# A change to a kernel

A Trainium2 kernel in Tile. Each change is traced through the code before it is run; then its result is given, and at the end why.

## The inputs

From the reference program:

~~~python
D_MODEL = 1024
BATCH = 1
SEQ = 512
DEPTH = 1
N_MEM = 256
A_HEADS = 8
A_HEAD_DIM = 64
A_WIDTH = A_HEADS * A_HEAD_DIM
IDX_HEADS = 8
IDX_DIM = 64
TOPK_MAX = 256
Q_BLOCK = 128
CONV_WIDTH = 512
CONV_K = 3
X_HEADS = 4
X_HEAD_DIM = D_MODEL // X_HEADS
D_FF = 2816
ROPE_THETA = 10000.0
EPS = 1e-6
SPLITS = (A_WIDTH, A_HEAD_DIM, A_HEAD_DIM, IDX_HEADS * IDX_DIM, IDX_DIM, IDX_HEADS,
          CONV_WIDTH, CONV_WIDTH, CONV_WIDTH, D_MODEL, D_MODEL)
IN_WIDTH = (A_WIDTH + 2 * A_HEAD_DIM + IDX_HEADS * IDX_DIM + IDX_DIM + IDX_HEADS
            + 3 * CONV_WIDTH + 2 * D_MODEL)
GRID_W = 64
H_A = 8
QK_NOPE = 64
QK_ROPE = 32
V_DIM_A = 64
Q_LORA = 256
KV_LORA = 128
H_B = 8
KV_B = 2
HD_B = 64
D_FF_2 = 4 * D_MODEL
PLE_DIM = 256
IN_SPLITS = [Q_LORA, KV_LORA + QK_ROPE, H_B * HD_B, KV_B * HD_B, KV_B * HD_B, D_MODEL, D_MODEL]
D_IN = sum(IN_SPLITS)
_drawn_inputs = setup_inputs
def setup_inputs(seed=0):
    out = dict(first_inputs(seed))
    for name, value in second_inputs(seed + 1).items():
        if name != "x":
            out[name + "_2"] = value
    return out
def setup_inputs(seed=0):
    import zlib
    import numpy as np
    out = dict(_drawn_inputs(seed))
    spreads = {}
    factors = {'ffn2_pre_g': 3.014,
     'ffn2_post_g': 4.015,
     'g_mix_2': 7.441,
     'g_qa_2': 8.0,
     'g_kva_2': 8.0,
     'g_qn_2': 8.0,
     'g_kn_2': 8.0,
     'g_ple_2': 200.0,
     'g_mlp_2': 6.025,
     'p_2': 3.69,
     'w_ple_gate_2': 5.183,
     'w_ple_2': 3.689}
    for name, (base, spread) in spreads.items():
        noise = np.random.default_rng([zlib.crc32(name.encode()), seed]).standard_normal(out[name].shape)
        drawn = base * np.exp(spread * noise) if base else spread * noise
        out[name] = __import__('jax').numpy.asarray(drawn.astype(out[name].dtype))
    for name, factor in factors.items():
        out[name] = (out[name] * factor).astype(out[name].dtype)
    return out
~~~

## The kernel

This version passes the check below. Parts that the changes do not touch are left out, as marked.

~~~python
import inspect
from contextlib import ExitStack
import numpy as np
import concourse.bass as bass
import concourse.tile as tile
from concourse import mybir
from concourse.masks import make_identity
from concourse._compat import with_exitstack
F32 = mybir.dt.float32
F32R = mybir.dt.float32r
I32 = mybir.dt.int32
AF = mybir.ActivationFunctionType
OP = mybir.AluOpType
AX = mybir.AxisListType
PSUM = bass.MemoryType.PSUM
P = 128
D = 1024
KD = D // P
S = 512
NT = S // P
M = 256
FF = 2816
KF = FF // P
FF2 = 4096
KF2 = FF2 // P
H = 8
TOPK = 128
EPS = 1e-6
NEG = -3.0e38
TAKEN = -3.4e38
TAKEN_BELOW = -3.2e38
MAGIC = float(0x5F3759DF - (1 << 30) - (1 << 22))
ROOT = -0.5 / 3.375**2
GAINS = ["ffn1_pre_g", "ffn1_post_g", "mix_pre_g", "mix_post_g", "mem_g", "xattn_pre_g",
         "xattn_post_g", "ffn2_pre_g", "ffn2_post_g", "g_mix_2", "g_mlp_2", "g_ple_2", "g_final_2"]
G_COL = {n: KD * i for i, n in enumerate(GAINS)}
G_QA = KD * len(GAINS)
G_KVA = G_QA + 2
G_QN = G_KVA + 1
G_KN = G_QN + 2
G_CONV = G_KN + 2
G_ALL = G_CONV + 12
T_KK, T_QI, T_VW, T_QA, T_CONV, T_GB, T_GA = 0, 1, 5, 6, 10, 22, 30
U_QL, U_CKV, U_KPE, U_KB, U_VB, U_QB, U_GA, U_GB = 0, 2, 3, 4, 5, 6, 10, 18
A, B = slice(0, S // 2), slice(S // 2, S)
HALVES = (A, B)
ALL = slice(0, S)
AHEAD = 5
BANKS = {"mm": 2, "lg": 3, "tt": 2, "o": 1}
SLOTS = {"b": 32, "t": 8, "u": 5}
def width(tok):
    return tok.stop - tok.start
class Net:
    def __init__(self, ctx, tc, a):
        self.tc, self.nc, self.a = tc, tc.nc, a
        pool = lambda name, bufs, **k: ctx.enter_context(tc.tile_pool(name=name, bufs=bufs, **k))
        self.cp = pool("cp", 1)
        self.xp = pool("xp", 16)
        self.slots = {t: pool(t + "p", n) for t, n in SLOTS.items()}
        self.sp = pool("sp", 2)
        self.wr = pool("wr", 2)
        self.wh = pool("wh", 5)
        self.wl = pool("wl", 5)
        self.banks = {t: pool(t, n, space=PSUM) for t, n in BANKS.items()}
        self.turn = 0
        self.attending = False
        self.n = 0
        self.rest = []
        self.due = None
        self.second = self.nc.vector
        self.lead = self.nc.vector
    def nm(self, s):
        self.n += 1
        return f"{s}{self.n}"
    def slot(self, tag, shape=(P, S), dt=F32):
        return self.slots[tag].tile(list(shape), dt, tag=tag, name=self.nm(tag), padded_shape=[P, S])
    def tmp(self, shape=(P, S), dt=F32):
        return self.slot("t", shape, dt)
    def big(self, shape=(P, S), dt=F32R):
        return self.slot("b", shape, dt)
    def xt(self, shape=(P, S), dt=F32R):
        return self.xp.tile(list(shape), dt, tag="x", name=self.nm("x"), padded_shape=[P, S])
    def small(self, tag, shape, bufs=2):
        return self.sp.tile(list(shape), F32, tag=tag, name=self.nm(tag), bufs=bufs)
    def bank(self, tag):
        return self.banks[tag].tile([P, S], F32, tag=tag, name=self.nm(tag))
    def pm(self):
        self.turn += 1
        tags = ("mm",) if self.attending else ("mm", "lg")
        return self.bank(tags[self.turn % len(tags)])
    def pa(self):
        return self.bank("tt")
    def load(self, src, shape):
        nc = self.nc
        n = int(np.prod(shape[1:]))
        raw, hi, lo = (
            pool.tile([P, n], dt, tag=tag, name=self.nm(tag), padded_shape=[P, 8 * P])
            for pool, dt, tag in ((self.wr, F32, "wr"), (self.wh, F32R, "wh"), (self.wl, F32R, "wl")))
        names = " ".join(f"d{i}" for i in range(len(shape) - 1))
        view = lambda t: t.rearrange(f"p ({names}) -> p {names}", **{f"d{i}": v for i, v in enumerate(shape[1:])})
        nc.sync.dma_start(view(raw), src)
        nc.scalar.copy(hi, raw)
        self.second.tensor_tensor(lo, raw, hi.bitcast(F32), op=OP.subtract)
        return view(hi), view(lo)
    def weights(self, w, n, nk, k0=0, count=1):
        if count == 1:
            hi, lo = self.load(self.a[w][n, :, k0 : k0 + nk, :], [P, nk, P])
            return [[(hi[:, k, :], lo[:, k, :]) for k in range(nk)]]
        src = self.a[w][n : n + count, :, k0 : k0 + nk, :].rearrange("n p k c -> p n k c")
        hi, lo = self.load(src, [P, count, nk, P])
        return [[(hi[:, i, k, :], lo[:, i, k, :]) for k in range(nk)] for i in range(count)]
    def lead_weights(self, w, n, nk, k0=0, tag="b"):
        nc = self.nc
        raw = self.wr.tile([P, nk, P], F32, tag="wr", name=self.nm("wr"), padded_shape=[P, 8, P])
        src = self.a[w][n, :, k0 : k0 + nk, :]
        cuts = [0, 4, nk] if len(self.early) > 1 else [0, nk]
        for c, d in zip(cuts, cuts[1:]):
            nc.sync.dma_start(raw[:, c:d], src[:, c:d])
            go = self.early.pop(0) if self.early else None
            if go is not None:
                go()
        out = []
        for k in range(0, nk, 4):
            c = min(4, nk - k)
            hi, lo = (self.slot(tag, (P, c * P), F32R).rearrange("p (k c) -> p k c", c=P) for _ in range(2))
            nc.scalar.copy(hi, raw[:, k : k + c])
            self.lead.tensor_tensor(lo, raw[:, k : k + c], hi.bitcast(F32), op=OP.subtract)
            out += [(hi[:, i, :], lo[:, i, :]) for i in range(c)]
        return out
    def mm3(self, ps, a, b, first, last):
        mm = self.nc.tensor.matmul
        mm(ps, lhsT=a[0], rhs=b[0], start=first, stop=False)
        mm(ps, lhsT=a[0], rhs=b[1], start=False, stop=False)
        mm(ps, lhsT=a[1], rhs=b[0], start=False, stop=last)
    def lin(self, wt, xs, tok=ALL, bank=None):
        out = (bank or self.pm)()[:, : width(tok)]
        for k, x in enumerate(xs):
            self.mm3(out, wt[k], (x[0][:, tok], x[1][:, tok]), k == 0, k == len(xs) - 1)
        return out
    def begin(self, jobs, step, fill=()):
        first, second = step(A), step(B)
        wts = []
        for w, n, xs, k0, _ in jobs:
            wts.append(self.lead_weights(w, n, len(xs), k0, "b" if wts else "u"))
        todo = first["post"] + first["body"] + first["norm"][:1]
        for go in self.rest:
            if todo:
                todo.pop(0)()
            go()
        self.rest = []
        for do in todo:
            do()
        todo = (second["post"][:2] + first["norm"][1:2] + second["post"][2:] + first["norm"][2:]
                + second["body"] + second["norm"])
        def advance():
            if todo:
                todo.pop(0)()
        for go in fill:
            go()
            advance()
        for _ in range(3):
            advance()
        for tok, d in zip(HALVES, (first, second)):
            waiting = []
            for (_, _, xs, _, put), wt in zip(jobs, wts):
                waiting.append((put, self.lin(wt, xs, tok)))
                advance()
                if not any(do in todo for do in d["norm"]):
                    while waiting:
                        put, ps = waiting.pop(0)
                        put(ps, tok)
            while any(do in todo for do in d["norm"]):
                advance()
            for put, ps in waiting:
                put(ps, tok)
        for do in todo:
            do()
    def stream(self, jobs, tail=0):
        mid = len(jobs) - tail
        for w, n, xs, k0, put in jobs[:mid]:
            put(self.lin(self.weights(w, n, len(xs), k0)[0], xs), ALL)
        wts = [self.weights(w, n, len(xs), k0)[0] for w, n, xs, k0, _ in jobs[mid:]]
        for (_, _, xs, _, put), wt in zip(jobs[mid:], wts):
            put(self.lin(wt, xs, A), A)
            self.rest.append(lambda xs=xs, put=put, wt=wt: put(self.lin(wt, xs, B), B))
    def split(self, src, parts, scale=None):
        nc = self.nc
        hi, lo = parts
        if scale is None:
            nc.scalar.copy(hi, src)
            nc.vector.tensor_tensor(lo, src, hi.bitcast(F32), op=OP.subtract)
        else:
            nc.scalar.activation(hi, src, AF.Copy, scale=scale)
            nc.vector.scalar_tensor_tensor(lo, src, scale, hi.bitcast(F32), op0=OP.mult, op1=OP.subtract)
        return hi, lo
    def pair(self, shape=(P, S), alloc=None):
        alloc = alloc or self.big
        return alloc(shape), alloc(shape)
    def g(self, name, k):
        if name in self.half:
            return self.halfg[:, self.half[name] + k : self.half[name] + k + 1]
        c = (G_COL[name] if isinstance(name, str) else name) + k
        return self.gains[:, c : c + 1]
    def rsqrt(self, v, tag, bufs=2):
        nc = self.nc
        shape = list(v.shape)
        y = self.small(tag, shape, bufs)
        t = self.small(tag + "t", shape)
        with self.tc.high_priority():
            nc.vector.tensor_scalar(y.bitcast(I32), v.bitcast(I32), -0.5, MAGIC, op0=OP.mult, op1=OP.add)
            nc.vector.tensor_tensor(t, y, y, op=OP.mult)
            nc.vector.tensor_tensor(t, t, v, op=OP.mult)
            nc.vector.scalar_tensor_tensor(t, t, 5 / 3, t, op0=OP.add, op1=OP.mult)
            nc.vector.scalar_tensor_tensor(y, t, 5 / 4, y, op0=OP.add, op1=OP.mult)
            nc.vector.tensor_tensor(t, y, y, op=OP.mult)
            nc.vector.tensor_tensor(t, t, v, op=OP.mult)
            nc.vector.scalar_tensor_tensor(y, t, 2 / 3, y, op0=OP.add, op1=OP.mult)
        return y
    def sumsq(self, srcs, tag="sh"):
        nc = self.nc
        n = srcs[0].shape[-1]
        sq = []
        for x in srcs:
            t = self.tmp((P, n)) if n > S // 2 else self.sp.tile([P, n], F32, tag=tag, name=self.nm(tag), bufs=4)
            nc.scalar.activation(t, x, AF.Square)
            sq.append(t)
        sums = [sq[:4], sq[4:-1], sq[-1:]] if len(sq) == KD else [[t] for t in sq]
        for eng, ts in zip((nc.gpsimd, nc.vector, None), sums):
            for t in ts[1:]:
                eng.tensor_tensor(ts[0], ts[0], t, op=OP.add)
        return [ts[0] for ts in sums]
    def rstd(self, accs, size, tag="r", bufs=4):
        nc = self.nc
        t = accs[0].shape[-1] // P
        ps = self.pa()
        for i in range(t):
            for j, acc in enumerate(accs):
                nc.tensor.matmul(ps[:, i : i + 1], lhsT=acc[:, i * P : (i + 1) * P], rhs=self.ones,
                                 start=j == 0, stop=j == len(accs) - 1)
        v = self.small("v", [P, t])
        nc.vector.tensor_scalar(v, ps[:, :t], ROOT / size, ROOT * EPS, op0=OP.mult, op1=OP.add)
        return self.rsqrt(v, tag, bufs)
    def rows(self, r, out):
        nc = self.nc
        t = r.shape[-1]
        ps = self.pa()
        for i in range(t):
            nc.tensor.transpose(ps[:, i * P : (i + 1) * P], r[:, i : i + 1].to_broadcast([P, P]), self.ident)
        nc.scalar.copy(out, ps[:, : t * P])
        return out
    def rowtile(self, shape=(P, S)):
        return self.sp.tile(list(shape), F32, tag="rows", name=self.nm("rows"), bufs=3, padded_shape=[P, S])
    def enter(self, gain, more=None):
        nc, h, due = self.nc, self.h, self.due
        self.due = None
        xs = [self.pair(alloc=self.xt) for _ in range(KD)]
        r = self.rowtile()
        def step(tok):
            at = {}
            def squares_f():
                at["f"] = self.sumsq([t[:, tok] for t in due[0]], "sf")
            def rstd_f():
                at["f"] = self.rstd(at["f"], D)
            def rows_f():
                at["f"] = self.rows(at["f"], self.rowtile((P, width(tok))))
            def body():
                for k in range(KD):
                    if due is not None:
                        f = due[0][k][:, tok]
                        eng = nc.vector if k in (0, 3, 6) else nc.gpsimd
                        eng.tensor_tensor(f, f, at["f"], op=OP.mult)
                        nc.vector.scalar_tensor_tensor(
                            h[k][:, tok], f, self.g(due[1], k), h[k][:, tok], op0=OP.mult, op1=OP.add)
                    if gain is not None:
                        self.split(h[k][:, tok], [t[:, tok] for t in xs[k]], self.g(gain, k))
            def squares():
                at["h"] = self.sumsq([t[:, tok] for t in h], "sh")
            def rstd():
                at["h"] = self.rstd(at["h"], D)
            def rows():
                self.rows(at["h"], r[:, tok])
                if more is not None:
                    more(tok, r, at["h"])
            return {"post": [squares_f, rstd_f, rows_f] if due is not None else [], "body": [body],
                    "norm": [squares, rstd, rows] if gain is not None else []}
        return xs, r, step
    def leave(self, f, gain):
        self.due = f, gain
    def setup(self):
        nc, a = self.nc, self.a
        c = lambda name, shape, dt=F32: self.cp.tile(shape, dt, tag=name, name=name)
# ... lines 292 to 297 left out
        def some(tok, ks):
            for k in ks:
                nc.sync.dma_start(self.h[k][:, tok], a["x"][k][:, tok])
        self.early = [lambda: some(A, range(4)), lambda: some(A, range(4, KD)), None, None, lambda: some(B, range(KD))]
        self.ident = c("ident", [P, P])
        make_identity(nc, self.ident)
        self.halves = c("halves", [P, 2])
        nc.gpsimd.dma_start(self.halves, a["halves"])
        self.halfg = c("half", [P, 2 * KD])
        self.half = {}
        for j, n in enumerate(("ffn1_post_g", "ffn2_post_g")):
            g = self.gains[:, G_COL[n] : G_COL[n] + KD]
            nc.vector.tensor_scalar(self.halfg[:, j * KD : (j + 1) * KD], g, 0.5, None, op0=OP.mult)
            self.half[n] = j * KD
    def table(self, name, alloc=None):
        t = (alloc or self.big)((P, S), F32)
        self.nc.scalar.dma_start(t, self.a[name])
        return t
    def down(self, w, f, k0, xs, add, tail=0):
        nc = self.nc
        def put(n):
            def go(ps, tok):
                if add:
                    nc.vector.tensor_tensor(f[n][:, tok], f[n][:, tok], ps, op=OP.add)
                else:
                    nc.scalar.copy(f[n][:, tok], ps)
            return go
        self.stream([(w, n, xs, k0, put(n)) for n in range(KD)], tail=tail)
    def ffn(self, pre, post, w1, w3, w2):
        nc = self.nc
        xs, r, step = self.enter(pre)
        f = [self.big(dt=F32) for _ in range(KD)]
        def up(n):
            t1, t3, u = self.tmp(), self.tmp(), self.pair()
            def first(ps, tok):
                nc.vector.tensor_tensor(t1[:, tok], ps, r[:, tok], op=OP.mult)
                nc.scalar.activation(t1[:, tok], t1[:, tok], AF.Silu)
            def second(ps, tok):
                nc.vector.tensor_tensor(t3[:, tok], ps, r[:, tok], op=OP.mult)
                nc.gpsimd.tensor_tensor(t3[:, tok], t3[:, tok], t1[:, tok], op=OP.mult)
                self.split(t3[:, tok], [t[:, tok] for t in u])
            return u, [(w1, n, xs, 0, first), (w3, n, xs, 0, second)]
        c = 0
        for size in (6, 8, 8):
            us, jobs = [], []
            for n in range(c, c + size):
                u, j = up(n)
                us.append(u)
                jobs += j
            if c == 0:
                self.begin(jobs[:AHEAD], step)
                jobs = jobs[AHEAD:]
            self.stream(jobs)
            self.down(w2, f, c, us, c > 0, tail=AHEAD if c + size == KF else 0)
            c += size
        self.leave(f, post)
    def rotated(self, w, n, xs, cos, sin, g=None, squares=None):
        nc = self.nc
        x, y = self.tmp(), self.tmp()
        def put(ps, tok):
            if squares is not None:
                nc.scalar.activation(squares[:, tok], ps, AF.Square)
            for b in range(4):
                src = slice(32 * (b ^ 1), 32 * (b ^ 1) + 32)
                nc.scalar.activation(y[32 * b : 32 * b + 32, tok], ps[src], AF.Copy, scale=1.0 if g is None else g[src])
            if g is None:
                nc.vector.tensor_tensor(x[:, tok], ps, cos[:, tok], op=OP.mult)
            else:
                nc.vector.scalar_tensor_tensor(x[:, tok], ps, g, cos[:, tok], op0=OP.mult, op1=OP.mult)
            nc.gpsimd.tensor_tensor(y[:, tok], y[:, tok], sin[:, tok], op=OP.mult)
            nc.vector.tensor_tensor(x[:, tok], x[:, tok], y[:, tok], op=OP.add)
        return x, (w, n, xs, 0, put)
    def heads(self, x):
        nc = self.nc
        out = []
        for e in range(2):
            own, other = slice(64 * e, 64 * e + 64), slice(64 - 64 * e, 128 - 64 * e)
            t = self.big()
            nc.scalar.copy(t[own], x[own])
            nc.vector.tensor_tensor(t[other], x[own], t[own].bitcast(F32), op=OP.subtract)
            out.append(t)
        return out
    def keys(self, x, e):
        nc = self.nc
        own, other = slice(64 * e, 64 * e + 64), slice(64 - 64 * e, 128 - 64 * e)
        hh, ll = self.big(), self.big()
        nc.scalar.copy(hh[own], x[own])
        nc.scalar.copy(hh[other], x[own])
        for o in (own, other):
            nc.vector.tensor_tensor(ll[o], x[own], hh[own].bitcast(F32), op=OP.subtract)
        return hh, ll
    def logits(self, ps, q, e, i, keys, n):
        mm = self.nc.tensor.matmul
        own = slice(64 * e, 64 * e + 64)
        qs = slice(i * P, i * P + P)
        hh, ll = keys
        mm(ps[:, :n], lhsT=q[:, qs], rhs=hh[:, :n], start=True, stop=False)
        mm(ps[:, :n], lhsT=q[own, qs], rhs=ll[own, :n], start=False, stop=True)
    def softmax(self, ps, scale, n, bias=None):
        nc = self.nc
        p = self.tmp((P, n))
        m, nb, z = (self.small(t, [P, 1], 8) for t in ("sm_m", "sm_b", "sm_z"))
        src = ps[:, :n]
        if bias is not None:
            nc.vector.tensor_tensor_reduce(out=p, in0=src, in1=bias, op0=OP.add, op1=OP.max, scale=1.0, scalar=NEG, accum_out=m)
            src = p
        else:
            nc.vector.tensor_reduce(out=m, in_=src, axis=AX.X, op=OP.max)
        if isinstance(scale, float):
            nc.vector.tensor_scalar(nb, m, -scale, None, op0=OP.mult)
        else:
            nc.vector.scalar_tensor_tensor(nb, m, -1.0, scale, op0=OP.mult, op1=OP.mult)
        nc.scalar.activation(p, src, AF.Exp, bias=nb, scale=scale, accum_out=z)
        nc.vector.reciprocal(z, z)
        self.scale(p, p, z)
        return p
    def scale(self, out, src, z):
        self.nc.vector.tensor_scalar(out, src, z, None, op0=OP.mult)
    def turned(self, ps_, j):
        nc = self.nc
        ps = self.pa()
        n = P * len(ps_)
        for b, p in enumerate(ps_):
            nc.tensor.transpose(ps[:, b * P : b * P + P], p[:, j * P : j * P + P], self.ident)
        hi, lo = self.slot("u", (P, n), F32R), self.slot("u", (P, n), F32R)
        nc.scalar.copy(hi, ps[:, :n])
        nc.vector.tensor_tensor(lo, ps[:, :n], hi.bitcast(F32), op=OP.subtract)
        return hi, lo
    def pv(self, ps_, v):
        mm = self.nc.tensor.matmul
        o = self.bank("o")
        last = len(v) - 1
        for j, vj in enumerate(v):
            hi, lo = self.turned(ps_, j)
            mm(o, lhsT=vj, rhs=hi, start=j == 0, stop=False)
            mm(o, lhsT=vj, rhs=lo, start=False, stop=j == last)
        low = self.slot("u", (64, S))
        self.nc.scalar.copy(low, o[64:128])
        return o, low
    def group(self, i, g, q, keys, v, ot, n, soft):
        nc = self.nc
        ps = []
        for j in range(4):
            hd = 4 * g + j
            l = self.bank("lg")
            self.logits(l, q[hd], hd % 2, i, keys, n)
            ps.append(soft(l, hd))
        yield
        o, low = self.pv(ps, v[: n // P])
        for e in range(2):
            for c in range(2):
                b = slice((2 * c + e) * P, (2 * c + e + 1) * P)
                nc.vector.tensor_tensor(
                    ot[2 * g + c][64 * e : 64 * e + 64, i * P : i * P + P], o[0:64, b], low[:, b], op=OP.add)
    def overlapped(self, units):
        last = None
        for u, work in units:
            next(u)
            for go in work:
                go()
            if last is not None:
                for _ in last:
                    pass
            last = u
        for _ in last:
            pass
    def values(self, ps, n):
        nc = self.nc
        v = self.sp.tile([P, P], F32R, tag="v64", name=self.nm("v64"), bufs=8)
        nc.scalar.copy(v[:, 0:64], ps)
        nc.vector.tensor_tensor(v[:, 64:128], ps, v[:, 0:64].bitcast(F32), op=OP.subtract)
        return v
    def projection(self, w, n, xs, r, alloc=None, light=False):
        nc = self.nc
        t = (alloc or self.tmp)((P, S), F32)
        def put(ps, tok):
            if light:
                nc.scalar.copy(t[:, tok], ps)
                if r is not None:
                    nc.gpsimd.tensor_tensor(t[:, tok], t[:, tok], r[:, tok], op=OP.mult)
            else:
                nc.vector.tensor_tensor(t[:, tok], ps, r[:, tok], op=OP.mult)
        return t, (w, n, xs, 0, put)
    def project(self, *args, **kw):
        t, job = self.projection(*args, **kw)
        self.stream([job])
        return t
    def mix(self):
        nc, h = self.nc, self.h
        cos, sin, cm = self.table("cos1"), self.table("sin1"), self.table("causal")
        def more(tok, r, rs):
            for t in (cos, sin):
                nc.gpsimd.tensor_tensor(t[:, tok], t[:, tok], r[:, tok], op=OP.mult)
        xs, r, step = self.enter("mix_pre_g", more)
# ... lines 492 to 500 left out
        for x, _ in turns[1:]:
# ... lines 502 to 509 left out
        first = self.cp.tile([P, P], F32, tag="first", name="first")
        nc.gpsimd.tensor_copy(first, cm[:, 384:512])
        bias = [first]
# ... lines 513 to 560 left out
        def units():
            for i in range(NT):
                for g in range(2):
                    yield self.group(i, g, qa, ka, v, ot, (i + 1) * P,
                                     lambda l, hd: self.softmax(l, 0.125, (i + 1) * P, bias[i])), [lambda: next(more_b, None)]
        self.overlapped(units())
        for _ in more_b:
            pass
        for _ in more_a:
            pass
        self.attending = False
        self.branch(gb, "w_b_out", bz)
        merged = self.merge(gb, ga, "w_a_out", [self.split(t, self.pair(alloc=self.xt)) for t in ot])
        f = [self.big(dt=F32) for _ in range(KD)]
        self.memory_parts()
        self.down("w_out", f, 0, merged, False, tail=AHEAD)
        self.leave(f, "mix_post_g")
    def gates(self, w, n, xs, r, count):
        tiles = []
        def steps():
            late = []
            def tanh():
                t = late.pop(0)
                self.nc.scalar.activation(t, t, AF.Tanh, scale=0.5)
            for i in range(count):
                t, job = self.projection(w, n + i, xs, r, self.big, True)
                tiles.append(t)
                self.stream([job])
                late.append(t)
                if len(late) > 1:
                    tanh()
                yield
            while late:
                tanh()
                yield
        return tiles, steps()
    def branch(self, gates, w, xs, done=None):
        for n in range(KD):
            if n % 2 == 0:
                ws = self.weights(w, n, 4, 0, 2)
            self.nc.vector.scalar_tensor_tensor(gates[n], gates[n], 1.0, self.lin(ws[n % 2], xs), op0=OP.add, op1=OP.mult)
            if done is not None:
                done(n)
    def merge(self, ga, gb, w, xb):
        merged = []
        def done(n):
            self.nc.vector.tensor_tensor(ga[n], ga[n], gb[n], op=OP.add)
            merged.append(self.split(ga[n], self.pair(alloc=self.xt), 0.5))
        self.branch(gb, w, xb, done)
        return merged
    def memory_parts(self):
        m = []
        for k in range(KD):
            t = self.tmp((P, M))
            self.nc.scalar.dma_start(t, self.a["mem"][k])
            m.append(t)
        r = self.rows(self.rstd(self.sumsq(m), D), self.rowtile((P, M)))
        self.mem = []
        for k in range(KD):
            t = self.big((P, 2 * M)).rearrange("p (c m) -> p c m", c=2)
            self.nc.gpsimd.tensor_tensor(m[k], m[k], r, op=OP.mult)
            self.mem.append(self.split(m[k], (t[:, 0], t[:, 1]), self.g("mem_g", k)))
    def memory(self):
        a, xs = self.a, self.mem
        keys = [self.big((P, 2 * M)).rearrange("p (c m) -> p c m", c=2) for _ in range(KD)]
        vals = {(c, j): self.pair() for c in range(2) for j in range(2)}
        def key(n):
            self.split(self.lin(self.weights("xattn_w_k", n, KD)[0], xs, slice(0, M)), (keys[n][:, 0], keys[n][:, 1]))
        def value(c):
            ps = [self.pm() for _ in range(2)]
            for k in range(0, KD, 2):
                hi, lo = self.load(a["xattn_w_v"][c, :, k : k + 2, :], [P, 2, S])
                for kk in range(2):
                    for j in range(2):
                        x = tuple(part[:, j * P : j * P + P] for part in xs[k + kk])
                        self.mm3(ps[j], x, (hi[:, kk, :], lo[:, kk, :]), k + kk == 0, k + kk == KD - 1)
            for j in range(2):
                self.split(ps[j], vals[c, j])
        work = [lambda n=n: key(n) for n in range(KD)] + [lambda c=c: value(c) for c in range(2)]
        return [(t[:, 0], t[:, 1]) for t in keys], vals, work
    def cross(self):
        nc, h = self.nc, self.h
        xs, r, step = self.enter("xattn_pre_g")
        keys, vals, work = self.memory()
        self.begin([], step, work)
        self.attending = True
        os_ = []
        def head(hd):
            q = [self.split(self.project("xattn_w_q", 2 * hd + d, xs, r), self.pair()) for d in range(2)]
            ps = []
            for i in range(NT):
                l = self.bank("lg")
                for d in range(2):
                    qq = tuple(part[:, i * P : i * P + P] for part in q[d])
                    self.mm3(l[:, :M], qq, keys[2 * hd + d], d == 0, d == 1)
                ps.append(self.softmax(l, 0.0625, M))
            yield
            pt = [self.turned(ps, j) for j in range(2)]
            for d in range(2):
                o = self.bank("o" if d else "lg")
                c = (hd % 2) * M + d * P
                for j in range(2):
                    vv = tuple(part[:, c : c + P] for part in vals[hd // 2, j])
                    self.mm3(o, vv, pt[j], j == 0, j == 1)
                os_.append(self.split(o, self.pair()))
        self.overlapped((head(hd), ()) for hd in range(4))
        self.attending = False
        f = [self.big(dt=F32) for _ in range(KD)]
        self.down("xattn_w_o", f, 0, os_, False, tail=AHEAD)
        self.leave(f, "xattn_post_g")
    def mix2(self):
        nc, h, a = self.nc, self.h, self.a
        rc, rs_ = (self.table(n) for n in ("cos3", "sin3"))
        rt = self.small("rtok", [P, NT], 1)
        def more(tok, r, rs):
            i = tok.start // P
            nc.vector.tensor_copy(rt[:, i : i + NT // 2], rs)
        xs, r, step = self.enter("g_mix_2", more)
        w = "w_in_2"
        projs = [self.projection(w, n, xs, r) for n in (U_QL, U_QL + 1, U_CKV, U_KPE)]
        ql, (ck, kp) = [p[0] for p in projs[:2]], [p[0] for p in projs[2:]]
        vb, job = self.projection(w, U_VB, xs, r, self.big)
        self.begin([p[1] for p in projs] + [job], step)
        self.attending = True
        ga, more_a = self.gates(w, U_GA, xs, r, KD)
        gb, more_b = self.gates(w, U_GB, xs, r, KD)
        sca = self.small("sca", [P, NT], 1)
        sk = self.sumsq([ck])
        sk = self.sumsq([ck])
        qs = [self.split(ql[k], self.pair(), self.g(G_QA, k)) for k in range(2)]
        rk = self.rstd(sk, P)
        next(more_a)
        rk = self.rows(rk, self.rowtile())
        nc.vector.tensor_tensor(ck, ck, rk, op=OP.mult)
        cs = self.split(ck, self.pair(), self.g(G_KVA, 0))
        rq = self.rstd(self.sumsq(ql), 2 * P)
        nc.vector.tensor_scalar(sca, rq, float(np.float32(96 ** -0.5)), None, op0=OP.mult)
        next(more_a)
        t = self.tmp()
        nc.vector.tensor_tensor(t[64:96], kp[96:128], rs_[96:128], op=OP.mult)
        nc.vector.tensor_tensor(kp[64:96], kp[64:96], rc[64:96], op=OP.mult)
        nc.vector.tensor_tensor(kp[64:96], kp[64:96], t[64:96], op=OP.add)
        kt = []
        for j in range(2):
# ... lines 705 to 724 left out
        state = {}
        def prepare(hd):
            bank = None if hd else lambda: self.bank("lg")
            if hd % 4 == 0:
# ... lines 729 to 755 left out
        def head_factors(sq):
            ps = self.pm()
            for i in range(NT):
                nc.tensor.matmul(ps[:, 2 * i : 2 * i + 2], lhsT=sq[:, i * P : i * P + P], rhs=self.halves, start=True, stop=True)
            v = self.small("v2", [P, 2 * NT])
            nc.vector.tensor_tensor(two(v), two(ps[:, : 2 * NT]), wide(r2), op=OP.mult)
            nc.vector.tensor_scalar(v, v, ROOT, ROOT * EPS, op0=OP.mult, op1=OP.add)
            y = self.rsqrt(v, "rh", 6)
            nc.vector.tensor_tensor(two(y), two(y), wide(rt), op=OP.mult)
            return y
# ... lines 766 to 780 left out
        def second_values():
            for j in range(NT):
                ps = self.pm()
                nc.tensor.transpose(ps[:, :P], vb[:, j * P : j * P + P], self.ident)
                for e in range(2):
                    vbs[e].append(self.values(ps[:, 64 * e : 64 * e + 64], j))
        qb, scb = [], []
        def queries(t):
            sq = self.tmp()
            x, job = self.rotated(w, U_QB + t, xs, *rot, self.g(G_QN, 0), sq)
            self.stream([job])
            sc = self.small("scb", [P, 2 * NT], 4)
            nc.vector.tensor_scalar(sc, head_factors(sq), 0.125, None, op0=OP.mult)
            scb.append(sc)
            qb.extend(self.heads(x))
        gate_a, gate_b = (lambda more=more: next(more, None) for more in (more_a, more_b))
        work = [[gate_a], [gate_a], [gate_a], [gate_a], [second_keys], [gate_a, second_values],
                [lambda: queries(0)], [lambda: queries(1)],
                [lambda: queries(2)], [lambda: queries(3)]] + [[gate_b]] * 6
        ready = prepare(0)
        for _ in range(3):
            next(more_a)
        def head(hd, q, keys, va):
            ps = []
            for i in range(NT):
                l = self.bank("lg")
                tok = slice(i * P, i * P + P)
                self.mm3(l, (q[0][:, tok], q[1][:, tok]), keys, True, True)
                ps.append(self.softmax(l, sca[:, i : i + 1], S))
            yield
            o, low = self.pv(ps, [va[j][:, hd % 4, :] for j in range(NT)])
            own = slice(64 * (hd % 2), 64 * (hd % 2) + 64)
            nc.vector.tensor_tensor(oa[hd // 2][own], o[0:64], low, op=OP.add)
        ob = []
        def units():
            for hd in range(H):
                yield head(hd, *ready[hd]), work.pop(0)
                if hd % 2 and hd + 1 < H:
                    ready.extend(prepare(hd + 1))
            for _ in more_a:
                pass
            ob.extend(self.big(dt=F32) for _ in range(4))
            for g in range(2):
                for i in range(NT):
                    yield self.group(i, g, qb, kbs[g], vbs[g], ob, S,
                                     lambda l, hd: self.softmax(l, scb[hd // 2][:, 2 * i + hd % 2 : 2 * i + hd % 2 + 1], S)), work.pop(0)
        self.overlapped(units())
        for _ in more_b:
            pass
        self.attending = False
        xa = [self.split(t, self.pair(alloc=self.xt)) for t in oa]
        self.branch(ga, "w_oa_2", xa)
        merged = self.merge(ga, gb, "w_ob_2", [self.split(t, self.pair()) for t in ob])
        self.down("w_o_2", h, 0, merged, True, tail=AHEAD)
    def mlp(self):
        nc, h = self.nc, self.h
        xs, r, step = self.enter("g_mlp_2")
        def up(n):
            t, u = self.tmp(), self.pair()
            def put(ps, tok):
                nc.vector.tensor_tensor(t[:, tok], ps, r[:, tok], op=OP.mult)
                nc.vector.scalar_tensor_tensor(t[:, tok], t[:, tok], 0.0, t[:, tok], op0=OP.max, op1=OP.mult)
                self.split(t[:, tok], [p[:, tok] for p in u])
            return u, ("w_up_2", n, xs, 0, put)
        for c in range(0, KF2, 8):
            us = [up(n) for n in range(c, c + 8)]
            jobs = [j for _, j in us]
            if c == 0:
                self.begin(jobs[:AHEAD], step)
                jobs = jobs[AHEAD:]
            self.stream(jobs)
            if c + 8 == KF2:
                self.ple_parts()
            self.down("w_down_2", h, c, [u for u, _ in us], True, tail=AHEAD if c + 8 == KF2 else 0)
    def ple_parts(self):
        self.ps_ = []
        for k in range(2):
            t = self.tmp()
            self.nc.scalar.dma_start(t, self.a["p_2"][k])
            self.ps_.append(self.split(t, self.pair()))
    def ple(self):
        nc, h = self.nc, self.h
        xs, r, step = self.enter("g_ple_2")
        pl = [self.big(dt=F32) for _ in range(KD)]
        def given(n):
            for i, wt in enumerate(self.weights("w_ple_2", n, 2, 0, 4)):
                nc.scalar.copy(pl[n + i], self.lin(wt, self.ps_))
        def job(n):
            t = self.tmp()
            def put(ps, tok):
                nc.vector.tensor_tensor(t[:, tok], ps, r[:, tok], op=OP.mult)
                nc.scalar.activation(t[:, tok], t[:, tok], AF.Sigmoid)
                nc.vector.tensor_tensor(t[:, tok], t[:, tok], pl[n][:, tok], op=OP.mult)
                nc.vector.tensor_tensor(h[n][:, tok], h[n][:, tok], t[:, tok], op=OP.add)
            return ("w_ple_gate_2", n, xs, 0, put)
        jobs = [job(n) for n in range(KD)]
        self.begin(jobs[:4], step, [lambda n=n: given(n) for n in (0, 4)])
        self.stream(jobs[4:], tail=4)
    def final(self):
        nc, h = self.nc, self.h
        def step(tok):
            at = {}
            def squares():
                at["r"] = self.sumsq([t[:, tok] for t in h])
            def rstd():
                at["r"] = self.rstd(at["r"], D)
            def rows():
                n = width(tok)
                outs = [self.tmp((P, 2 * n)).rearrange("p (k t) -> p k t", k=2) for _ in range(KD // 2)]
                shared = {3: None, 5: None, 7: None}
                for k in shared:
                    shared[k] = outs[k // 2][:, k % 2]
                    nc.scalar.activation(shared[k], h[k][:, tok], AF.Copy, scale=self.g("g_final_2", k))
                r = self.rows(at["r"], self.rowtile((P, n)))
                for k in range(KD):
                    t = outs[k // 2]
                    if k in shared:
                        nc.gpsimd.tensor_tensor(t[:, k % 2], t[:, k % 2], r, op=OP.mult)
                    else:
                        nc.vector.scalar_tensor_tensor(
                            t[:, k % 2], h[k][:, tok], self.g("g_final_2", k), r, op0=OP.mult, op1=OP.mult)
                    if k % 2:
                        nc.sync.dma_start(self.a["out"][k - 1 : k + 1, :, tok].rearrange("k p t -> p k t"), t)
            return {"post": [squares, rstd, rows], "body": [], "norm": []}
        self.begin([], step)
@with_exitstack
def net_kernel(ctx: ExitStack, tc: tile.TileContext, a, upto=99):
    net = Net(ctx, tc, a)
    net.setup()
    steps = [
        lambda: net.ffn("ffn1_pre_g", "ffn1_post_g", "ffn1_w1", "ffn1_w3", "ffn1_w2"),
        net.mix,
        net.cross,
        lambda: net.ffn("ffn2_pre_g", "ffn2_post_g", "ffn2_w1", "ffn2_w3", "ffn2_w2"),
        net.mix2,
        net.mlp,
        net.ple,
# ... lines 918 to 926 left out
def _tiles(w, cols=None):
    w = np.asarray(w)
    if cols is not None:
        w = w[:, cols]
    k, n = w.shape
    return np.ascontiguousarray(w.reshape(k // P, P, n // P, P).transpose(2, 1, 0, 3))
def _feature_major(x):
    x = np.asarray(x)
    t, d = x.shape
    return np.ascontiguousarray(x.T.reshape(d // P, P, t))
def _columns_1():
    r = np.arange
    q_a, k_a, v_a, q_i, k_i, w_i = r(0, 512), r(512, 576), r(576, 640), r(640, 1152), r(1152, 1216), r(1216, 1224)
    gate_b, gate_c, conv_in = r(1224, 1736), r(1736, 2248), r(2248, 2760)
    g_a, g_b = r(2760, 3784), r(3784, 4808)
    cols = [k_a, k_i, q_i, v_a, w_i, v_a[:56], q_a]
    for j in range(4):
        s = slice(j * P, j * P + P)
        cols += [gate_c[s], conv_in[s], gate_b[s]]
    return np.concatenate(cols + [g_b, g_a])
_HALVES_64 = np.concatenate([np.arange(0, 16), np.arange(32, 48), np.arange(16, 32), np.arange(48, 64)])
_SWAP_32 = np.concatenate([np.arange(16, 32), np.arange(0, 16)])
def _columns_2():
    r = np.arange
    k_pe = r(384, 416)
    heads = lambda start, n: np.concatenate([start + 64 * i + _HALVES_64 for i in range(n)])
    return np.concatenate([r(0, 256), r(256, 384), k_pe, k_pe[_SWAP_32], k_pe, k_pe[_SWAP_32],
                           heads(928, 2), r(1056, 1184), heads(416, 8), r(1184, 3232)])
def _columns_qb():
    plain = [96 * h + np.arange(64) for h in range(H)]
    turned = []
    for c in (0, 4):
        rope = [96 * h + 64 + np.arange(32) for h in range(c, c + 4)]
        turned += rope + [r[_SWAP_32] for r in rope]
    return np.concatenate(plain), np.concatenate(turned)
def _angles(pos, dim):
    e = -np.arange(0, dim, 2, dtype=np.float32) / np.float32(dim)
    inv = (10000.0 ** e.astype(np.float64)).astype(np.float32)
    return pos.astype(np.float32)[:, None] * inv[None, :]
def _tables():
# ... lines 967 to 969 left out
    out["cos1"] = np.tile(np.cos(a), (4, 1))
    out["sin1"] = np.tile(np.concatenate([np.sin(a), -np.sin(a)]), (2, 1))
    b = np.concatenate([_angles(t // 64, 32).T, _angles(t % 64, 32).T])
    out["cos2"] = np.tile(np.cos(b), (4, 1))
    out["sin2"] = np.tile(np.concatenate([np.sin(b), -np.sin(b)]), (2, 1))
# ... lines 975 to 977 left out
    out["cos3"] = np.tile(np.cos(c), (8, 1))
    out["sin3"] = np.tile(np.concatenate([-np.sin(c), np.sin(c)]), (4, 1))
# ... lines 980 to 986 left out
def _arrays(i):
# ... lines 988 to 994 left out
    for n in ("g_qn_2", "g_kn_2"):
        g = i[n][0][_HALVES_64]
        swapped = np.concatenate([g[32:], g[:32]])
        cols += [np.tile(g, 2)[:, None], np.tile(swapped, 2)[:, None]]
# ... lines 999 to 1015 left out
def kernel(**inputs):
# ... lines 1017 to 1020 left out
    a = {n: nc.dram_tensor(f"in_{n}", v.shape, mybir.dt.from_np(v.dtype), kind="ExternalInput").ap()
         for n, v in arrays.items()}
    a["out"] = nc.dram_tensor("out_0", (KD, P, S), F32, kind="ExternalOutput").ap()
# ... lines 1024 to 1029 left out
~~~

## The check

Each version is built for the chip and then run in the instruction-level simulator with its race detector on. The run must end, and the outputs must be finite and agree with the reference within bounds. A version can fail by a data race, a semaphore race, a deadlock, NaN or inf, wrong values, a read of memory that it has not written, or a refusal by the build. The simulator fills memory that was never written with NaN and refuses most reads of bytes that still belong to an earlier tile. Tile gives a tile its slot at its first write; tiles of one tag take their slots in the order in which the code first writes them, while other ready work may be reordered; a deadlock over slots is found when the kernel is built. The race detector takes semaphore waits and drains, with what follows from them, as order. Queue order serves between TensorE's matmuls and transposes, except in the row-tile case below; on another engine it does not order a compute instruction's write after an earlier compute instruction's read, whatever the distance. It also counts as data races, when nothing orders them, two engines on one PSUM bank and 32-partition quadrant, reads included; two matmuls from different row tiles of one tiling mode into one bank and quadrant; and two Pool instructions in which different Q7 cores both read or both write the same 16 partitions, the cores being counted from each operand's start partition. A wait on an engine's compute instruction covers its earlier compute instructions. Most reads of SBUF or PSUM bytes last written under another tensor's name are refused, padding included.

## Change 1, to the kernel above

~~~diff
--- before.py
+++ after.py
@@ -46,6 +46,11 @@
 HALVES = (A, B)
 ALL = slice(0, S)
 AHEAD = 5
+LEAD = "ubbbb"
+F1 = F2 = F3 = 0
+F4 = ()
+URGENT = 1
+LATE = {"ffn1": (8, 3), "cross": (8, 3), "ffn2": (5, 0), "mlp": (5, 0), "mix": (5, 0), "mix2": (5, 0)}
 BANKS = {"mm": 2, "lg": 3, "tt": 2, "o": 1}
 SLOTS = {"b": 32, "t": 8, "u": 5}
 def width(tok):
@@ -64,6 +69,7 @@
         self.banks = {t: pool(t, n, space=PSUM) for t, n in BANKS.items()}
         self.turn = 0
         self.attending = False
+        self.spared = False
         self.n = 0
         self.rest = []
         self.due = None
@@ -119,10 +125,11 @@
             go = self.early.pop(0) if self.early else None
             if go is not None:
                 go()
+        make = self.xt if tag == "x" else lambda shape: self.slot(tag, shape, F32R)
         out = []
         for k in range(0, nk, 4):
             c = min(4, nk - k)
-            hi, lo = (self.slot(tag, (P, c * P), F32R).rearrange("p (k c) -> p k c", c=P) for _ in range(2))
+            hi, lo = (make((P, c * P)).rearrange("p (k c) -> p k c", c=P) for _ in range(2))
             nc.scalar.copy(hi, raw[:, k : k + c])
             self.lead.tensor_tensor(lo, raw[:, k : k + c], hi.bitcast(F32), op=OP.subtract)
             out += [(hi[:, i, :], lo[:, i, :]) for i in range(c)]
@@ -140,8 +147,8 @@
     def begin(self, jobs, step, fill=()):
         first, second = step(A), step(B)
         wts = []
-        for w, n, xs, k0, _ in jobs:
-            wts.append(self.lead_weights(w, n, len(xs), k0, "b" if wts else "u"))
+        for (w, n, xs, k0, _), tag in zip(jobs, LEAD):
+            wts.append(self.lead_weights(w, n, len(xs), k0, tag) if tag != "w" else self.weights(w, n, len(xs), k0)[0])
         todo = first["post"] + first["body"] + first["norm"][:1]
         for go in self.rest:
             if todo:
@@ -175,11 +182,12 @@
                 put(ps, tok)
         for do in todo:
             do()
-    def stream(self, jobs, tail=0):
+    def stream(self, jobs, tail=0, spare=0):
         mid = len(jobs) - tail
         for w, n, xs, k0, put in jobs[:mid]:
             put(self.lin(self.weights(w, n, len(xs), k0)[0], xs), ALL)
-        wts = [self.weights(w, n, len(xs), k0)[0] for w, n, xs, k0, _ in jobs[mid:]]
+        wts = [self.lead_weights(w, n, len(xs), k0, "x") if i < spare else self.weights(w, n, len(xs), k0)[0]
+               for i, (w, n, xs, k0, _) in enumerate(jobs[mid:])]
         for (_, _, xs, _, put), wt in zip(jobs[mid:], wts):
             put(self.lin(wt, xs, A), A)
             self.rest.append(lambda xs=xs, put=put, wt=wt: put(self.lin(wt, xs, B), B))
@@ -217,6 +225,11 @@
             nc.vector.scalar_tensor_tensor(y, t, 2 / 3, y, op0=OP.add, op1=OP.mult)
         return y
     def sumsq(self, srcs, tag="sh"):
+        if URGENT:
+            with self.tc.high_priority():
+                return self._sumsq(srcs, tag)
+        return self._sumsq(srcs, tag)
+    def _sumsq(self, srcs, tag="sh"):
         nc = self.nc
         n = srcs[0].shape[-1]
         sq = []
@@ -240,13 +253,14 @@
         v = self.small("v", [P, t])
         nc.vector.tensor_scalar(v, ps[:, :t], ROOT / size, ROOT * EPS, op0=OP.mult, op1=OP.add)
         return self.rsqrt(v, tag, bufs)
-    def rows(self, r, out):
-        nc = self.nc
+    def row(self, r):
         t = r.shape[-1]
         ps = self.pa()
         for i in range(t):
-            nc.tensor.transpose(ps[:, i * P : (i + 1) * P], r[:, i : i + 1].to_broadcast([P, P]), self.ident)
-        nc.scalar.copy(out, ps[:, : t * P])
+            self.nc.tensor.transpose(ps[:, i * P : (i + 1) * P], r[:, i : i + 1].to_broadcast([P, P]), self.ident)
+        return ps[:, : t * P]
+    def rows(self, r, out):
+        self.nc.scalar.copy(out, self.row(r))
         return out
     def rowtile(self, shape=(P, S)):
         return self.sp.tile(list(shape), F32, tag="rows", name=self.nm("rows"), bufs=3, padded_shape=[P, S])
@@ -313,7 +327,7 @@
         t = (alloc or self.big)((P, S), F32)
         self.nc.scalar.dma_start(t, self.a[name])
         return t
-    def down(self, w, f, k0, xs, add, tail=0):
+    def down(self, w, f, k0, xs, add, late=(0, 0)):
         nc = self.nc
         def put(n):
             def go(ps, tok):
@@ -322,7 +336,7 @@
                 else:
                     nc.scalar.copy(f[n][:, tok], ps)
             return go
-        self.stream([(w, n, xs, k0, put(n)) for n in range(KD)], tail=tail)
+        self.stream([(w, n, xs, k0, put(n)) for n in range(KD)], *late)
     def ffn(self, pre, post, w1, w3, w2):
         nc = self.nc
         xs, r, step = self.enter(pre)
@@ -348,7 +362,7 @@
                 self.begin(jobs[:AHEAD], step)
                 jobs = jobs[AHEAD:]
             self.stream(jobs)
-            self.down(w2, f, c, us, c > 0, tail=AHEAD if c + size == KF else 0)
+            self.down(w2, f, c, us, c > 0, LATE[post[:4]] if c + size == KF else (0, 0))
             c += size
         self.leave(f, post)
     def rotated(self, w, n, xs, cos, sin, g=None, squares=None):
@@ -365,7 +379,7 @@
             else:
                 nc.vector.scalar_tensor_tensor(x[:, tok], ps, g, cos[:, tok], op0=OP.mult, op1=OP.mult)
             nc.gpsimd.tensor_tensor(y[:, tok], y[:, tok], sin[:, tok], op=OP.mult)
-            nc.vector.tensor_tensor(x[:, tok], x[:, tok], y[:, tok], op=OP.add)
+            (nc.gpsimd if self.spared and F1 else nc.vector).tensor_tensor(x[:, tok], x[:, tok], y[:, tok], op=OP.add)
         return x, (w, n, xs, 0, put)
     def heads(self, x):
         nc = self.nc
@@ -374,7 +388,7 @@
             own, other = slice(64 * e, 64 * e + 64), slice(64 - 64 * e, 128 - 64 * e)
             t = self.big()
             nc.scalar.copy(t[own], x[own])
-            nc.vector.tensor_tensor(t[other], x[own], t[own].bitcast(F32), op=OP.subtract)
+            (nc.gpsimd if self.spared and F2 else nc.vector).tensor_tensor(t[other], x[own], t[own].bitcast(F32), op=OP.subtract)
             out.append(t)
         return out
     def keys(self, x, e):
@@ -384,7 +398,7 @@
         nc.scalar.copy(hh[own], x[own])
         nc.scalar.copy(hh[other], x[own])
         for o in (own, other):
-            nc.vector.tensor_tensor(ll[o], x[own], hh[own].bitcast(F32), op=OP.subtract)
+            (nc.gpsimd if self.spared and F3 else nc.vector).tensor_tensor(ll[o], x[own], hh[own].bitcast(F32), op=OP.subtract)
         return hh, ll
     def logits(self, ps, q, e, i, keys, n):
         mm = self.nc.tensor.matmul
@@ -393,7 +407,7 @@
         hh, ll = keys
         mm(ps[:, :n], lhsT=q[:, qs], rhs=hh[:, :n], start=True, stop=False)
         mm(ps[:, :n], lhsT=q[own, qs], rhs=ll[own, :n], start=False, stop=True)
-    def softmax(self, ps, scale, n, bias=None):
+    def softmax(self, ps, scale, n, bias=None, pool=False):
         nc = self.nc
         p = self.tmp((P, n))
         m, nb, z = (self.small(t, [P, 1], 8) for t in ("sm_m", "sm_b", "sm_z"))
@@ -409,10 +423,10 @@
             nc.vector.scalar_tensor_tensor(nb, m, -1.0, scale, op0=OP.mult, op1=OP.mult)
         nc.scalar.activation(p, src, AF.Exp, bias=nb, scale=scale, accum_out=z)
         nc.vector.reciprocal(z, z)
-        self.scale(p, p, z)
+        self.scale(p, p, z, pool)
         return p
-    def scale(self, out, src, z):
-        self.nc.vector.tensor_scalar(out, src, z, None, op0=OP.mult)
+    def scale(self, out, src, z, pool=False):
+        (self.nc.gpsimd if pool else self.nc.vector).tensor_scalar(out, src, z, None, op0=OP.mult)
     def turned(self, ps_, j):
         nc = self.nc
         ps = self.pa()
@@ -440,7 +454,7 @@
         for j in range(4):
             hd = 4 * g + j
             l = self.bank("lg")
-            self.logits(l, q[hd], hd % 2, i, keys, n)
+            self.logits(l, q[hd], hd % 2, i, keys, max(n, 2 * P))
             ps.append(soft(l, hd))
         yield
         o, low = self.pv(ps, v[: n // P])
@@ -573,7 +587,7 @@
         merged = self.merge(gb, ga, "w_a_out", [self.split(t, self.pair(alloc=self.xt)) for t in ot])
         f = [self.big(dt=F32) for _ in range(KD)]
         self.memory_parts()
-        self.down("w_out", f, 0, merged, False, tail=AHEAD)
+        self.down("w_out", f, 0, merged, False, LATE["mix"])
         self.leave(f, "mix_post_g")
     def gates(self, w, n, xs, r, count):
         tiles = []
@@ -666,11 +680,12 @@
         self.overlapped((head(hd), ()) for hd in range(4))
         self.attending = False
         f = [self.big(dt=F32) for _ in range(KD)]
-        self.down("xattn_w_o", f, 0, os_, False, tail=AHEAD)
+        self.down("xattn_w_o", f, 0, os_, False, LATE["cross"])
         self.leave(f, "xattn_post_g")
     def mix2(self):
         nc, h, a = self.nc, self.h, self.a
         rc, rs_ = (self.table(n) for n in ("cos3", "sin3"))
+        self.spared = True
         rt = self.small("rtok", [P, NT], 1)
         def more(tok, r, rs):
             i = tok.start // P
@@ -685,7 +700,6 @@
         ga, more_a = self.gates(w, U_GA, xs, r, KD)
         gb, more_b = self.gates(w, U_GB, xs, r, KD)
         sca = self.small("sca", [P, NT], 1)
-        sk = self.sumsq([ck])
         sk = self.sumsq([ck])
         qs = [self.split(ql[k], self.pair(), self.g(G_QA, k)) for k in range(2)]
         rk = self.rstd(sk, P)
@@ -806,7 +820,7 @@
                 l = self.bank("lg")
                 tok = slice(i * P, i * P + P)
                 self.mm3(l, (q[0][:, tok], q[1][:, tok]), keys, True, True)
-                ps.append(self.softmax(l, sca[:, i : i + 1], S))
+                ps.append(self.softmax(l, sca[:, i : i + 1], S, pool=i in F4))
             yield
             o, low = self.pv(ps, [va[j][:, hd % 4, :] for j in range(NT)])
             own = slice(64 * (hd % 2), 64 * (hd % 2) + 64)
@@ -831,7 +845,7 @@
         xa = [self.split(t, self.pair(alloc=self.xt)) for t in oa]
         self.branch(ga, "w_oa_2", xa)
         merged = self.merge(ga, gb, "w_ob_2", [self.split(t, self.pair()) for t in ob])
-        self.down("w_o_2", h, 0, merged, True, tail=AHEAD)
+        self.down("w_o_2", h, 0, merged, True, LATE["mix2"])
     def mlp(self):
         nc, h = self.nc, self.h
         xs, r, step = self.enter("g_mlp_2")
@@ -851,7 +865,7 @@
             self.stream(jobs)
             if c + 8 == KF2:
                 self.ple_parts()
-            self.down("w_down_2", h, c, [u for u, _ in us], True, tail=AHEAD if c + 8 == KF2 else 0)
+            self.down("w_down_2", h, c, [u for u, _ in us], True, LATE["mlp"] if c + 8 == KF2 else (0, 0))
     def ple_parts(self):
         self.ps_ = []
         for k in range(2):
@@ -891,14 +905,16 @@
                 for k in shared:
                     shared[k] = outs[k // 2][:, k % 2]
                     nc.scalar.activation(shared[k], h[k][:, tok], AF.Copy, scale=self.g("g_final_2", k))
-                r = self.rows(at["r"], self.rowtile((P, n)))
+                row = self.row(at["r"])
+                r = self.rowtile((P, n))
+                nc.scalar.copy(r, row)
                 for k in range(KD):
                     t = outs[k // 2]
                     if k in shared:
                         nc.gpsimd.tensor_tensor(t[:, k % 2], t[:, k % 2], r, op=OP.mult)
                     else:
                         nc.vector.scalar_tensor_tensor(
-                            t[:, k % 2], h[k][:, tok], self.g("g_final_2", k), r, op0=OP.mult, op1=OP.mult)
+                            t[:, k % 2], h[k][:, tok], self.g("g_final_2", k), row, op0=OP.mult, op1=OP.mult)
                     if k % 2:
                         nc.sync.dma_start(self.a["out"][k - 1 : k + 1, :, tok].rearrange("k p t -> p k t"), t)
             return {"post": [squares, rstd, rows], "body": [], "norm": []}
~~~

### Trace

1. Hunks in order.
- Constants: `LEAD = "ubbbb"`, `F1 = F2 = F3 = 0`, `F4 = ()`, `URGENT = 1`, `LATE` as (tail, spare) pairs.
- `self.spared` added.
- `lead_weights`: tag "x" draws `hi`, `lo` from `self.xt` (pool `xp`, 16 slots).
- `begin`: tags taken from `LEAD`.
- `stream`: the first `spare` tail jobs load weights into "x" tiles.
- `sumsq` wrapped in `high_priority`.
- `rows` split into `row` (returns a "tt" PSUM view) and a copy.
- `down`, `ffn`: `late` replaces `tail`.
- `rotated`, `heads`, `keys`, `softmax`, `scale`: engine switches on F1 to F4.
- `group`: logits width `max(n, 2 * P)` into an "lg" bank.
- `mix`, `cross`, `mix2`, `mlp`: `LATE` entries; one `sumsq([ck])` removed.
- `final`: VectorE reads `row` in PSUM in place of `r`.

2. Switches. All flags are 0 or empty, so every switched instruction stays on `nc.vector`. `"ubbbb"` gives "u" to job 0 and "b" to the rest, as before. `zip(jobs, LEAD)` would drop a sixth job; the printed calls pass 5, 5, 5, 4 and 0 jobs. The `begin` call of `mix` is left out. `post[:4]` yields "ffn1" and "ffn2", both keys of `LATE`. The (5, 0) entries equal the old `tail=AHEAD`.

3. Tail (8, 3) in `ffn1`, last group: c = 14, size 8, `len(xs)` = 8, `mid` = 0. Jobs 0 to 2 use `lead_weights(..., "x")`: two chunks of 4, each `hi` and `lo` of shape (128, 512) F32R, so 4 tiles a job and 12 "x" tiles. Jobs 3 to 7 use `weights`: 5 "wh" and 5 "wl" tiles, exactly the pool sizes. Are 12 "x" slots free? The 16 `xs` tiles from `enter` were last read by the up jobs in `self.stream(jobs)`, written earlier in the code and independent of the down weights. All 16 release, 12 are taken. `self.early` holds five entries: the first lead job pops two (its cuts are [0, 4, nk]), the second two, the third one, so it is empty here and no stray DMA fires.

4. Do these 12 tiles block the next `enter`? They stay live until the B-half matmuls in `self.rest`. In `begin`, `todo` is [squares_f, rstd_f, rows_f, body, squares], interleaved with `go()`:
- squares_f(A), rest0; rstd_f, rest1; rows_f, rest2; body(A), rest3; squares, rest4; rest5 to rest7.
`body` holds the first writes of the 16 new `xs` tiles, through `self.split(h[k][:, tok], ...)`. Four slots are free; the other 12 wait for rest0 to rest2, which precede `body` in the code. Do rest0 to rest2 need anything `body` blocks? They need a bank from `pm` and a `put`. Earlier holders of "mm" and "lg" are freed by their own `put` on `f[n]`, which needs no "x" slot. spare = 3 matches the three steps ahead of `body`, and no cycle forms.

5. The lead weights of the next `begin` come before the rest. They take 4 "u" and up to 16 "b" tiles, none of "wh"/"wl", so the five held weight tiles do not block them. "b" pressure: `us` (16) and `f` (8) stay live until the last rest in both versions, since every B job reads all of `us`; the peak is unchanged. "wr" has 2 slots; each `raw` frees after its copy and subtract, whose targets were shown available in step 3.

6. `cross`, (8, 3). `os_` are `self.pair()` tiles of tag "b", 8 pairs, so nk = 8 again. The `xs` of `cross` are last read by `project("xattn_w_q", ...)` of head 3, before `down`. The following `ffn2` has `due` set by `leave`, so three post steps again precede `body`. Coverage: with `mid` = 0 and `add` False, `f[n][:, A]` is written by `put(..., A)` and `f[n][:, B]` by rest n. squares_f(A) reads only A columns; the B steps run after `self.rest = []`. Every read has its writer.

7. `group` with i = 0: n = 128 becomes 256 for the logits. The matmuls read `hh[:, :256]` and `ll[own, :256]`. `keys` writes `hh[own]`, `hh[other]` and both halves of `ll` over all 512 columns. The call producing `ka` is left out; the trip i = 3 reads 512 columns of the same tiles. Output `ps[:, :256]` fits one bank, `start=True` opens the group, and `softmax` still reads `ps[:, :128]` because its lambda passes `(i + 1) * P`. `v[: n // P]` keeps the original n. For i = 1 to 3 and for `mix2`, `max` returns n. Values are the same.

8. Removed `sumsq([ck])`. With n = 512 it allocated one "t" tile and wrote one Square that nothing read. The remaining call produces `sk` from the same `ck`, and its read of `ck` is still tracked ahead of `tensor_tensor(ck, ck, rk)`. One fewer "t" slot is used.

9. `high_priority` on `_sumsq`. Tags "sf"/"sh" have 4 buffers for 8 squares. sq0 to sq3 fill them; GpSimd adds sq1 to sq3 into sq0, freeing three; sq4 to sq6 take them; VectorE adds sq5, sq6 into sq4, freeing two; sq7 takes one. Three stay live until `rstd`. First writes within a tag keep code order whatever the priority, and priority moves only ready work, so data order is preserved by tracked dependencies. Squares drawn from "t" follow the same per-tag order.

10. `final`. `row` is a "tt" bank, n = 256 columns, t = 2 transposes, fully written over `ps[:, :256]`. New operand: `scalar_tensor_tensor(t, h[k], g, row)` has one PSUM tensor input, one SBUF input and an SBUF pointer scalar. The Trainium skill, "PSUM — Partial Sum Buffer", allows VectorE at most one tensor input from PSUM, which holds. GpSimd still reads `r` in SBUF for k = 3, 5, 7.

11. Can the ScalarE `copy(r, row)` and the VectorE reads at k = 0, 1, 2, 4, 6 meet on the bank? The same skill page counts read against read by two engines on one bank and quadrant as a collision, and no data dependency links these reads. All of them name one tile, `ps`, and Tile's bank overlap tracking serialises any same-bank pair of two engines within a tensor, so the VectorE reads wait for the copy. `turned` and `values` have a similar pair but are ordered through `hi` and `v[:, 0:64]`; here the tracker alone carries the order.

12. "tt" slots in `final` (2 banks): rstd(A), row(A), rstd(B), row(B). rstd(A) frees after its `tensor_scalar`; row(A) now lives until the k = 6 read. rstd(B) takes the first bank, row(B) takes whichever frees. The readers of row(A) need `outs` "t" slots: four tiles, first written in order k = 3, 5, 7, 0. Other holders are the four `ple` tail tiles, freed by the rest jobs earlier in the code. For B, four more follow the A stores. The `outs` tiles wait on the "tt" bank of `row`, which work earlier in the code frees.

13. Weighing. No certain fault was found. Possible ones, in order met: a slot cycle on "x" at build, closed by rest0 to rest2 needing nothing that `body` blocks; then the riskiest new access, the VectorE read of `row` beside `nc.scalar.copy(r, row)`, closed by both naming the single tile from `ps = self.pa()`. The version is expected to pass.

Verdict before the run: it passes the check (chance of passing: 66 in 100).

### Result

The version passed the check.

## Why change 1 passed

A near version read memory that it had not written, or went out of bounds:

~~~text
RuntimeError: Attempt to read data for sbuf tensor h0_94 (id: 6) accessed memory that's uninitialized
~~~

From that version to this one (the hunks that bear on the fault; 19 others are left out):

~~~diff
--- before.py
+++ after.py
@@ -47,6 +47,9 @@
 ALL = slice(0, S)
 AHEAD = 5
-LEAD = "ubwww"
-LATE = {"tail": 8, "spare": 3}
+LEAD = "ubbbb"
+F1 = F2 = F3 = 0
+F4 = ()
+URGENT = 1
+LATE = {"ffn1": (8, 3), "cross": (8, 3), "ffn2": (5, 0), "mlp": (5, 0), "mix": (5, 0), "mix2": (5, 0)}
 BANKS = {"mm": 2, "lg": 3, "tt": 2, "o": 1}
 SLOTS = {"b": 32, "t": 8, "u": 5}
~~~

The fragile place is `LEAD`, because the loads of `h` ride on `lead_weights`. `self.early` has five entries, and the last is `some(B, range(KD))`, the DMA of columns 256 to 511 of `h`. Only `lead_weights` pops entries. In the first `begin`, job 0 pops two and job 1 pops two, since `len(self.early) > 1` gives two cuts. Job 2 sees one entry and pops it. `LEAD = "ubbbb"` sends job 2 through `lead_weights`, so the load is written before `step(B)` reads `h`.

With `LEAD = "ubwww"`, jobs 2 to 4 go to `self.weights`, which pops nothing. Four entries are gone and the B load is still pending when the B steps run. The message names `h0_94` as uninitialized; the reader is likely `self.split(h[k][:, tok], ...)` or the Square in `sumsq`, at k = 0. The deciding rule comes from the code: three `lead_weights` calls must precede the first B read.

The 12 "x" weight tiles hold because the rest jobs need nothing that `body` blocks. The VectorE read of `row` has one PSUM tensor input, as the Trainium skill, "PSUM — Partial Sum Buffer", requires, and it shares one tile with the ScalarE copy, so Tile orders the two. A chip run of either version: not run.

The trace in hindsight. Steps 2 and 3 decided it: `"ubbbb"` keeps the old tags, and the 2 + 2 + 1 pops empty `self.early`. The trace used that count only to exclude a stray DMA and did not tie the fifth entry to the B half of `h`.

Step 12 is false at "freed by the rest jobs earlier in the code": `rows` for A precedes rest2 and rest3. It holds because 4 tail tiles plus 4 `outs` fit the 8 "t" slots.

Step 5 is false at "whose targets were shown available in step 3": step 3 covers "x", "wh" and "wl", not the "u" and "b" targets of the lead weights. After `cross`, 16 `os_` tiles, 8 `f` tiles and 16 lead tiles make 40 against 32 "b" slots, so some lead weights wait for the last rest job; this holds because the rest jobs need no new "b" or "wr" slot. `f` also outlives the last rest, since `body` reads it for B.

Steps 2, 4, 5 and 7 rested on left-out lines (the `begin` of `mix`, the call producing `ka`). The result settles both doubts of step 13 for the check: no "x" slot cycle, no bank conflict on `row`.

To carry over. When a change reroutes jobs between two loaders, check whether one of them has a side effect such as popping deferred input DMAs, and count the pops against the list up to the first read of each loaded range.
